# A change to a kernel

A Trainium2 kernel in raw Bass. Each change is traced through the code before it is run; then its result is given, and at the end why.

## The inputs

From the reference program:

~~~python
D_MODEL = 1024
BATCH = 1
SEQ = 256
DEPTH = 1
DEC_BATCH = 8
DEC_SEQ = 8
PAST_LEN = 2048
PAGE_SIZE = 128
MIX_WIDTH = D_MODEL
RET_WIDTH = MIX_WIDTH // 2
RET_HEADS = 4
RET_HEAD_DIM = RET_WIDTH // RET_HEADS
MLSTM_WIDTH = MIX_WIDTH - RET_WIDTH
MLSTM_HEADS = 4
MLSTM_HEAD_DIM = MLSTM_WIDTH // MLSTM_HEADS
CONV_WIDTH = 4
CHUNK = 128
ROPE_BASE = 10000.0
N_EXPERTS = 32
TOP_K = 4
D_FF = D_MODEL
SWIGLU_LIMIT = 7.0
SWIGLU_ALPHA = 1.702
EXPERT_BLOCK = 128
N_MOD = 6
EPS = 1e-6
PROJ_SIZES = (RET_WIDTH, RET_WIDTH, RET_WIDTH, RET_WIDTH, 2 * MLSTM_WIDTH, MLSTM_WIDTH, MLSTM_WIDTH, MLSTM_HEADS, MLSTM_HEADS)
PROJ_COLS = sum(PROJ_SIZES)
kernel_name = 'hybrid_retention_mlstm_moe_step'
_drawn_inputs = setup_inputs
def setup_inputs(seed: int = 0) -> dict:
    key = jax.random.key(seed)
    ks = iter(jax.random.split(key, 32))
    f32 = jnp.float32
    def nrm(shape, scale):
        return jax.random.normal(next(ks), shape, f32) * scale
    return {
        'x_prompt': nrm((BATCH, SEQ, D_MODEL), 1.0),
        'x_sample': nrm((DEC_BATCH, DEC_SEQ, D_MODEL), 1.0),
        'c_prompt': nrm((BATCH, D_MODEL), 1.0),
        'c_sample': nrm((DEC_BATCH, D_MODEL), 1.0),
        'state_ret': nrm((DEPTH, DEC_BATCH, RET_HEADS, RET_HEAD_DIM, RET_HEAD_DIM), 0.5),
        'state_mlstm_c': nrm((DEPTH, DEC_BATCH, MLSTM_HEADS, MLSTM_HEAD_DIM, MLSTM_HEAD_DIM), 0.5),
        'state_mlstm_n': nrm((DEPTH, DEC_BATCH, MLSTM_HEADS, MLSTM_HEAD_DIM), 0.5),
        'state_mlstm_m': nrm((DEPTH, DEC_BATCH, MLSTM_HEADS), 1.0),
        'state_conv': nrm((DEPTH, DEC_BATCH, CONV_WIDTH - 1, 2 * MLSTM_WIDTH), 1.0),
        'w_mod': nrm((DEPTH, D_MODEL, N_MOD * D_MODEL), 0.5 * D_MODEL ** -0.5),
        'b_mod': nrm((DEPTH, N_MOD * D_MODEL), 0.02),
        'g_mix': 1.0 + nrm((DEPTH, D_MODEL), 0.02),
        'g_ffn': 1.0 + nrm((DEPTH, D_MODEL), 0.02),
        'w_in': nrm((DEPTH, D_MODEL, PROJ_COLS), D_MODEL ** -0.5),
        'b_igate': nrm((DEPTH, MLSTM_HEADS), 0.1),
        'b_fgate': jnp.linspace(3.0, 6.0, MLSTM_HEADS, dtype=f32)[None, :] + nrm((DEPTH, MLSTM_HEADS), 0.1),
        'w_conv': nrm((DEPTH, CONV_WIDTH, 2 * MLSTM_WIDTH), CONV_WIDTH ** -0.5),
        'b_conv': nrm((DEPTH, 2 * MLSTM_WIDTH), 0.02),
        'g_ret': 1.0 + nrm((DEPTH, RET_HEADS, RET_HEAD_DIM), 0.02),
        'g_mlstm': 1.0 + nrm((DEPTH, MLSTM_HEADS, MLSTM_HEAD_DIM), 0.02),
        'w_out': nrm((DEPTH, MIX_WIDTH, D_MODEL), MIX_WIDTH ** -0.5),
        'w_router': nrm((DEPTH, D_MODEL, N_EXPERTS), D_MODEL ** -0.5),
        'b_router': nrm((DEPTH, N_EXPERTS), 0.01),
        'w_up': nrm((DEPTH, N_EXPERTS, D_MODEL, 2 * D_FF), D_MODEL ** -0.5),
        'b_up': nrm((DEPTH, N_EXPERTS, 2 * D_FF), 0.02),
        'w_down': nrm((DEPTH, N_EXPERTS, D_FF, D_MODEL), D_FF ** -0.5),
        'b_down': nrm((DEPTH, N_EXPERTS, D_MODEL), 0.02),
        'g_final': 1.0 + nrm((D_MODEL,), 0.02),
    }
def setup_inputs(seed=0):
    import zlib
    import numpy as np
    out = dict(_drawn_inputs(seed))
    spreads = {}
    factors = {'g_ffn': 3.414,
     'g_ret': 7.69,
     'g_mlstm': 8.0,
     'b_router': 5.831,
     'b_up': 8.0,
     'b_down': 33.583,
     'g_final': 9.349}
    for name, (base, spread) in spreads.items():
        noise = np.random.default_rng([zlib.crc32(name.encode()), seed]).standard_normal(out[name].shape)
        drawn = base * np.exp(spread * noise) if base else spread * noise
        out[name] = __import__('jax').numpy.asarray(drawn.astype(out[name].dtype))
    for name, factor in factors.items():
        out[name] = (out[name] * factor).astype(out[name].dtype)
    return out
~~~

## The kernel

This version passes the check below. Parts that the changes do not touch are left out, as marked.

~~~python
import numpy as np
import concourse.bass as bass
from concourse import mybir
from contextlib import ExitStack
D = 1024
KD = D // 128
SEQ, NSEQ, TS = 256, 8, 8
NTOK = SEQ + NSEQ * TS
NT = 3
ROWS = [128, 128, 64]
H = 4
HD = 128
# ... lines 13 to 23 left out
def constant_tables():
# ... lines 25 to 52 left out
    t["seqmask"] = ((i[:, None] // TS) == np.arange(NSEQ)[None, :]).astype(f)
# ... lines 54 to 59 left out
def gate_selectors():
    s = np.zeros((128, 4, NTOK), np.float32)
    cond = np.concatenate([np.zeros(SEQ, int), 1 + np.arange(NSEQ * TS) // TS])
# ... lines 63 to 65 left out
def build(nc, a):
# ... lines 67 to 72 left out
    with ctx:
        WORDS = 53200
        mem = ctx.enter_context(nc.sbuf_tensor("mem", [128, WORDS], F32))
        psum = ctx.enter_context(nc.psum_tensor("psum", [128, 8, 512], F32))
# ... lines 77 to 108 left out
        def K(name, *shape):
            v = tabs[name]
            return at(const_off[name], *(shape or (v.shape[1],)))
        ident = K("ident")
        ones = K("ones")
# ... lines 114 to 125 left out
        m0all = at(take(32), NSEQ, H)
        m0tok = at(take(4), 4)
        cdec = at(take(64), 2, 32)
        nT = at(take(64), 2, 32)
# ... lines 130 to 172 left out
        xpp = at(o, KD, 3 + SEQ); xps = at(o + KD * (3 + SEQ), KD, NSEQ, 3 + TS)
        o += KD * (3 + SEQ) + KD * NSEQ * (3 + TS)
# ... lines 175 to 191 left out
        S0_near = at(o, 2, NSEQ, HD + 1); brow = at(o, 512)
        o += 2 * NSEQ * (HD + 1)
        QM = at(o, 2, NSEQ, 72); QMF = at(o, 2, 576); o += 1152
# ... lines 195 to 198 left out
        km = at(o, NT, 512); o += 1536
        gtok = at(o, NT, 8); o += 24
        nrow = at(o, 128); o += 128
        mlS = at(o, H, NSEQ); o += 32
# ... lines 203 to 205 left out
        def S0(i):
            return S0_near[:, i] if i < 2 else at(2 * SLOT + (i - 2) * NSEQ * (HD + 1), NSEQ, HD + 1)
# ... lines 208 to 217 left out
        def S(name):
            if name not in sems:
                sems[name] = ctx.enter_context(nc.semaphore(name))
            return sems[name]
# ... lines 222 to 258 left out
            def step(ins):
                n[0] += 1
                ins.then_inc(S(name), 1)
                eng.wait_ge(S(name), n[0])
# ... lines 263 to 277 left out
        for n in range(4, 16):
# ... lines 279 to 281 left out
            elif c.startswith("mqk"):
# ... lines 283 to 285 left out
            else:
                OUTS += [f"{c}_{t}" for t in range(NT)]
                if c == "mv":
                    OUTS += [f"km{t}" for t in range(NT)] + ["conv0", "conv1"]
# ... lines 290 to 303 left out
        def _(sp):
# ... lines 305 to 307 left out
            def load_state(i):
                src = a["state_mlstm_c"] if i >= H else a["state_ret"]
                sp.dma_start(S0(i)[:, :, 0:HD], src[0][:, i % H].rearrange("b d e -> d b e"))\
                    .then_inc(S(f"S0_in{i}"), 16)
            for n in range(NCH):
# ... lines 313 to 316 left out
                if n == 14:
# ... lines 318 to 326 left out
                    sp.dma_start(gateF_s[0:64, :], a["gate_rows"][1:1 + NSEQ, D:2 * D].unsqueeze(1).to_broadcast([NSEQ, TS, D]))                        .then_inc(S("gates_in"), 16)
# ... lines 328 to 330 left out
                if n == 6:
# ... lines 332 to 340 left out
                    sp.dma_start(m0tok[0:NSEQ * TS, :], a["state_mlstm_m"][0].unsqueeze(1).to_broadcast([NSEQ, TS, H]))\
# ... lines 342 to 368 left out
            for i in range(2 * H):
                sp.wait_ge(S("carriedS"), i + 1)
                dst = a["c_s"] if i >= H else a["ret_s"]
                sp.dma_start(dst[0][:, i % H].rearrange("b d e -> d b e"), S0(i)[:, :, 0:HD]).then_inc(S("S0_out"), 16)
            sp.wait_ge(S("S0_out"), 16 * 2 * H)
            for c in (2, 3, 4, 5, 0, 1):
                if c < 4:
                    sp.wait_ge(used[c], USES[c])
                elif c == 5:
# ... lines 378 to 411 left out
        def _(pe):
# ... lines 413 to 448 left out
            def cumulate():
                pe.wait_ge(S("logf_ready"), 1)
                for t in range(NT):
                    n = ROWS[t]
                    tri = K("tri") if t < 2 else K("triS")
# ... lines 454 to 518 left out
            for n in range(4, 16):
# ... lines 520 to 566 left out
                if name == "mqk1":
# ... lines 568 to 579 left out
                    for t in range(NT):
                        last = pe.matmul(psum[0:ROWS[t], q % BANKS, 8 * t:8 * t + 8], lgTm[:, tok(t)],
                                         K("fold")[:, 0:8], start=True, stop=True)
                    last.then_inc(S("projected"), 1)
                if name == "mv":
                    pe.wait_ge(S("qk_ready"), 1)
                    for t in range(NT):
                        q = Q[f"km{t}"]
                        bank_free(q)
                        for h in range(H):
                            last = pe.transpose(psum[0:ROWS[t], q % BANKS, 128 * h:128 * h + 128],
                                                qkT[:, H + h, tok(t)], ident)
                        last.then_inc(S("projected"), 1)
                    pe.wait_ge(S("cbuf_ready"), 1)
                    for u in range(2):
                        q = Q[f"conv{u}"]
                        bank_free(q)
                        for k in range(4):
                            last = pe.transpose(psum[0:27, q % BANKS, 128 * k:128 * k + 128], cbuf[:, 4 * u + k, :], ident)
                        last.then_inc(S("projected"), 1)
                if name == "rg":
                    gate_rows()
                if name == "rv":
                    for h in range(2 * H):
                        src = (rq, rk)[h // H]
                        pe.wait_ge(S("rotated"), h // H + 1)
                        q = Q[f"rT{h}"]
                        bank_free(q)
                        for t in range(NT):
                            last = pe.transpose(psum[:, q % BANKS, tok(t)],
                                                src[0:ROWS[t], t, 128 * (h % H):128 * (h % H) + 128],
                                                ident[0:ROWS[t], 0:ROWS[t]])
                        last.then_inc(S("projected"), 1)
            def intra(g):
                kind, t = GROUPS[g]
                n = ROWS[t]
                w = HD + kind
# ... lines 617 to 622 stand in the diff
                                     start=True, stop=True)
                last.then_inc(S("intra_done"), 1)
            def inter_prompt(kind):
                w = HD + kind
                src = qkT if kind else rT
                pe.wait_ge(S("carried"), kind + 1)
                for h in range(H):
                    last = pe.matmul(psum[:, 4 + h // 2, 129 * (h % 2):129 * (h % 2) + w],
                                     src[:, h, tok(1)], Cst[:, kind, h, 0:w], start=True, stop=True)
                last.then_inc(S("inter_done"), 1)
            def state_prompt(g):
                kind, t = GROUPS[g]
                w = HD + kind
                kt = km if kind else rk
                pe.wait_ge(S("keys_ready"), 1 + kind)
                if g:
                    pe.wait_ge(S("carried"), g)
                for h in range(H):
                    v = vaug[:, t, h, :] if kind else rv[:, t, 128 * h:128 * h + 128]
                    last = pe.matmul(psum[:, 6 + h // 2, 129 * (h % 2):129 * (h % 2) + w],
                                     kt[:, t, 128 * h:128 * h + 128], v, start=True, stop=True)
                last.then_inc(S("state_done"), 1)
            def inter_sample(i):
                kind, h = divmod(i, H)
                w = HD + kind
                pe.wait_ge(S(f"S0_in{i}"), 16)
                if kind:
                    pe.wait_ge(S("ncol_ready"), h + 1)
                pe.wait_ge(S("qmask_ready"), i + 1)
                for j in range(4):
                    for v in range(2):
                        b = 4 * v + j
                        last = pe.matmul(psum[32 * v:32 * v + 32, 4 + h // 2, 129 * (h % 2):129 * (h % 2) + w],
                                         QMF[:, i % 2, 64 * b + 32 * v:64 * b + 32 * v + 32], S0(i)[:, b, 0:w],
                                         start=(j == 0), stop=(j == 3))
                last.then_inc(S("inter_done"), 1)
            def state_sample(i):
                kind, h = divmod(i, H)
                kt = km if kind else rk
                pe.wait_ge(S("vmask_ready"), i + 1)
                if i == 0:
                    pe.wait_ge(S("carried"), 4)
                elif i == 1:
                    pe.wait_ge(S("sT_ready"), 6)
                else:
                    pe.wait_ge(S("carriedS"), i - 1)
                for u in range(2):
# ... lines 670 to 679 stand in the diff
                intra(g)
                if g == 0:
                    pe.wait_ge(S("evacuated"), NQ)
                if GROUPS[g][1] == 1:
                    inter_prompt(GROUPS[g][0])
                if g:
                    scores(g + 1)
                state_prompt(g)
                late_mod_rows(g)
            intra(4)
# ... lines 690 to 702 stand in the diff
                    pe.wait_ge(S("evac2"), k - 1)
                for t in range(NT):
                    last = pe.transpose(psum[:, TURN_BANKS[k], tok(t)], y[0:ROWS[t], t, 128 * (k % H):128 * (k % H) + 128],
                                        ident[0:ROWS[t], 0:ROWS[t]])
                last.then_inc(S("proj2"), 1)
            for c in (0, 1):
                take_chunk(20 + c)
            def out_product(t, u, ks=range(KD)):
                i = 2 * t + u
                w = slot8((20 + u) % 4)
                if i >= 2:
                    pe.wait_ge(S("residual"), i - 1)
                for k in ks:
                    if t < 2:
                        last = pe.matmul(psum[:, 6 + u, :], hT[:, k, tok(t)], w[:, k, :],
                                         start=(k == 0), stop=(k == KD - 1))
                        continue
                    for v in range(2):
                        last = pe.matmul(psum[64 * v:64 * v + 64, 6 + u, 0:256], hT[:, k, tok(t)],
                                         w[:, k, 256 * v:256 * v + 256], start=(k == 0), stop=(k == KD - 1))
                if ks[-1] == KD - 1:
                    last.then_inc(S("outproj"), 1)
            def turn_normed(t):
                n = ROWS[t]
                pe.wait_ge(S("xn2_ready"), t + 1)
                if t:
                    pe.wait_ge(S("h2_ready"), t)
                for k in range(KD):
                    last = pe.transpose(flat(0, D)[:, 128 * k:128 * k + n], yfin[0:n, t, 128 * k:128 * k + 128],
                                        ident[0:n, 0:n])
                last.then_inc(S("xn2_turned"), 1)
            def route_tile(t):
                pe.wait_ge(S("h2_ready"), t + 1)
                if t:
                    pe.wait_ge(S("lgT_ready"), t)
# ... lines 738 to 742 left out
            def turn_logits(t):
# ... lines 744 to 747 left out
                pe.matmul(psum[0:n, 5, 32 * t:32 * t + 32], lgT[:, tok(t)], K("fold"), start=True, stop=True)\
# ... lines 749 to 786 left out
            pe.transpose(psum[0:32, 2, 0:128], nT[:, 1, :], ident)
# ... lines 788 to 1013 left out
        def _(act):
# ... lines 1015 to 1058 left out
            evac("nstate", [(nT[:, 0, :], psum[:, bq("nstate"), 0:32])])
# ... lines 1060 to 1065 left out
            def log_sigmoid():
                act.wait_ge(S("fabs_ready"), 1)
                fa = gt["fabs"].rearrange("p t h -> p (t h)")
                act.activation(fa, fa, ACT.Exp, scale=-1.0).then_inc(S("fexp"), 1)
# ... lines 1070 to 1079 left out
            for n in range(4, 16):
# ... lines 1081 to 1083 left out
                elif name.startswith("mqk"):
                    for m in range(4):
                        k = 4 * int(name[3:]) + m
                        p = psum[:, bq(f"{name}_{m}"), :]
                        evac(f"{name}_{m}", [(xpp[:, k, 3:], p[:, 0:SEQ]),
                                             (xps[:, k, :, 3:], p[:, SEQ:NTOK].rearrange("p (b t) -> p b t", b=NSEQ))])
# ... lines 1090 to 1125 left out
                if name == "mv":
                    for t in range(NT):
                        evac(f"km{t}", [(km[0:ROWS[t], t, :], bank(Q[f"km{t}"], ROWS[t]))])
# ... lines 1129 to 1133 left out
                if name == "rv":
                    for h in range(2 * H):
                        evac(f"rT{h}", [(rT[:, h, :], psum[:, bq(f"rT{h}"), 0:NTOK])])
                    decays(2)
                    act.wait_ge(S("exps_in"), 1)
                    for v in (gt["wint"].rearrange("p t h -> p (t h)"), gt["expm"].rearrange("p t h -> p (t h)"),
                              cdec[:, 1, :]):
                        act.activation(v, v, ACT.Exp)
                    act.activation(cdec[:, 0, 0:4], cdec[:, 0, 0:4], ACT.Exp).then_inc(S("exps_done"), 1)
                if name == "rg":
                    evac("gateA_s", [(gateA_s, bank(Q["gateA_s"]))])
                    act.wait_ge(S("evacuated"), Q["rg_2"] + 1)
                    for t in range(NT):
                        last = act.activation(rg[0:ROWS[t], t, :], rg[0:ROWS[t], t, :], ACT.Silu)
                    last.then_inc(S("gate_act"), 1)
            def late_rows(j):
                act.wait_ge(S("late_rows"), j + 1)
                act.copy(modr_late[:, j, :], psum[:, j % 2, 0:128]).then_inc(S("late_copied"), 1)
            def pair_view(bank0, w):
                return psum[:, bank0:bank0 + 2, 0:258].rearrange("p b (h e) -> p b h e", h=2)[:, :, :, 0:w]
            act.wait_ge(S("evacuated"), NQ)
            for t in range(NT):
                last = act.activation(mo[0:ROWS[t], t, :], mo[0:ROWS[t], t, :], ACT.Sigmoid)
            last.then_inc(S("gate_act"), 1)
            late_rows(0)
            act.wait_ge(S("intra_done"), 2)
            act.copy(comb[:, 1].rearrange("p (a h) e -> p a h e", a=2), pair_view(2, HD + 1)).then_inc(S("combined"), 1)
            act.wait_ge(S("state_done"), 2)
            act.wait_ge(S("gates_in"), 16 * GATES_IN)
            act.copy(Cst[:, 1].rearrange("p (a h) e -> p a h e", a=2), pair_view(6, HD + 1)).then_inc(S("carried"), 1)
            for j in range(1, 4):
                late_rows(j)
            act.dma_start(a["m_p"][0], gt["mt"][127:128, 1, :]).then_inc(S("state_out"), 16)
            act.dma_start(a["m_s"][0], gt["mt"][TS - 1:64:TS, 2, :]).then_inc(S("state_out"), 16)
            act.wait_ge(S("carried"), 3)
# ... lines 1169 to 1174 stand in the diff
            act.dma_start(x2[0:64, 2, :], a["x_sample"].rearrange("b t d -> (b t) d")).then_inc(S("x_in"), 16)
            def take_mixed(k):
                act.wait_ge(S("proj2"), k + 1)
                act.activation(hT[:, k, :], psum[:, TURN_BANKS[k], 0:NTOK], ACT.Copy, scale=parT[:, k, 31:32])\
                    .then_inc(S("evac2"), 1)
            for k in range(H):
                take_mixed(k)
            act.wait_ge(S("n_rows"), 1)
            act.copy(tmpB[0:32, 0, :], psum[0:32, 2, 0:128])
            act.copy(tmpB[0:4, 1, :], psum[0:4, 2, 128:256]).then_inc(S("n_copied"), 1)
            act.wait_ge(S("late_turned"), 1)
            act.copy(modT[:, 24:40, :], psum[:, 3, :].rearrange("p (t c) -> p t c", t=16)[:, :, 0:9])\
                .then_inc(S("late_in_place"), 1)
            for k in range(H, KD):
                take_mixed(k)
            act.wait_ge(S("n_copied"), 1)
            act.dma_start(a["n_s"][0].rearrange("b h d -> (b h) d"), tmpB[0:32, 0, :]).then_inc(S("state_out"), 16)
            act.dma_start(a["n_p"][0, 0], tmpB[0:4, 1, :]).then_inc(S("state_out"), 16)
            def square_half(t, u):
                i = 2 * t + u
                act.wait_ge(S("residual"), i + 1)
                act.wait_ge(S("squares"), 3 + i)
                act.activation(li[0:ROWS[t], u, :], x2[0:ROWS[t], t, 512 * u:512 * u + 512], ACT.Square,
                               accum_out=ss[0:ROWS[t], 3 + i:4 + i]).then_inc(S("squares"), 1)
            def copy_logits(t):
                act.wait_ge(S("routerT"), t + 1)
                act.copy(lgT[:, tok(t)], psum[:, 4, tok(t)]).then_inc(S("lgT_ready"), 1)
            def take_part(t, part):
                n = ROWS[t]
                if part == 0:
                    act.wait_ge(S("h2_rows"), t + 1)
                    src = rows_of(t)[0:n]
                else:
                    act.wait_ge(S(f"rest{part - 1}"), t + 1)
                    src = yfin[0:n, t, :]
# ... lines 1210 to 1242 left out
            def sigmoid(it, slots):
                n = 8 * slots
                act.wait_ge(S("gate_ready"), it + 1)
                act.activation(sg.rearrange("p u n -> p (u n)")[:, 0:n], gt_.rearrange("p u n -> p (u n)")[:, 0:n],
                               ACT.Sigmoid, scale=1.702).then_inc(S("sig_ready"), 1)
# ... lines 1248 to 1319 left out
        def _(pool):
# ... lines 1321 to 1329 left out
            pool.memset(cdec, 0.0)
            pool.memset(vaug[:, :, :, HD:HD + 1], 1.0).then_inc(S("zeroed"), 1)
            pool.wait_ge(S("zeroed"), 1)
            def rstd(out, src, scale):
                step(pool.tensor_scalar(out, src, scale, EPS, ALU.mult, ALU.add))
# ... lines 1335 to 1338 left out
            for k in range(KD):
                last = pool.tensor_copy(xps[:, k, :, 0:3], parT[:, k, 7:31].rearrange("p (b j) -> p b j", b=NSEQ))
            last.then_inc(S("xps_ready"), 1)
            pool.wait_ge(S("evacuated"), Q["mqk1_3"] + 1)
            pool.wait_ge(S("xps_ready"), 1)
            pool.tensor_copy(cbuf[:, :, 0:3], xpp[:, :, SEQ:SEQ + 3])
            for k in range(KD):
                last = pool.tensor_copy(cbuf[:, k, 3:27].rearrange("p (b j) -> p b j", b=NSEQ), xps[:, k, :, TS:TS + 3])
            last.then_inc(S("cbuf_ready"), 1)
            pool.wait_ge(S("cbuf_ready"), 1)
            pool.memset(h2p[64:128, :, 2, :], 0.0).then_inc(S("h2p_zero"), 1)
            pool.wait_ge(S("h2p_zero"), 1)
            def mask_queries(i):
                q = (qkT if i >= H else rT)[:, i % H, SEQ:NTOK].rearrange("p (b t) -> p b t", b=NSEQ)
                pool.tensor_copy(QM[:, i % 2, :, 0:TS], q).then_inc(S("qmask_ready"), 1)
            def mask_values(i):
                h = i % H
                v = vaug[0:64, 2, h, 0:HD] if i >= H else rv[0:64, 2, 128 * h:128 * h + 128]
                pool.tensor_tensor(vmask(i)[0:64, :, :], v.unsqueeze(1).to_broadcast([64, 4, HD]),
                                   K("quadmask")[0:64, :].unsqueeze(2).to_broadcast([64, 4, HD]),
                                   ALU.mult).then_inc(S("vmask_ready"), 1)
            def head_rstd(g):
                pool.wait_ge(S("moments"), g + 1)
                n = ROWS[GROUPS[g][1]]
                rstd(hr[0:n, :], mv2[0:n, :, 1], 1.0).then_inc(S("head_rstd"), 1)
            pool.wait_ge(S("evacuated"), Q["rT7"] + 1)
            mask_queries(0)
            mask_queries(1)
            pool.wait_ge(S("conv_out"), 32)
            mask_values(0)
            for g in range(4):
                head_rstd(g)
            pool.wait_ge(used[3], USES[3])
            for i in range(1, 2 * H):
                if i >= 2:
# ... lines 1374 to 1386 stand in the diff
            pool.tensor_copy(ones_bf, ones).then_inc(S("P_zero"), 1)
            pool.wait_ge(S("stateS_done"), 2 * H)
            pool.wait_ge(S("P_zero"), 1)
            pool.memset(bparts[32:64, :], 0.0).then_inc(S("bparts_zero"), 1)
            pool.wait_ge(S("bparts_zero"), 1)
            pool.wait_ge(S("bias_in"), 16)
            head_rstd(5)
            def split_bias(part):
                step(pool.tensor_copy(bias_parts[:, part, :], bias))
                first = (0, 64, 96)[part]
                if part < 2:
                    step(pool.tensor_tensor(bias, bias, bias_parts[:, part, :], ALU.subtract))
                for q in range(4):
                    pool.dma_start(bparts[first:first + NE, 768 * q:768 * q + 768],
                                   bias_parts[32 * q:32 * q + 32, part, :]).then_inc(S("bparts_in"), 16)
            def row_rstd(t):
                pool.wait_ge(S("squares"), 5 + 2 * t)
                n = ROWS[t]
                r = rs[0:n, t:t + 1]
                step(pool.tensor_scalar(r, ss[0:n, 3 + 2 * t:4 + 2 * t], ss[0:n, 4 + 2 * t:5 + 2 * t], 1.0 / D,
                                        ALU.add, ALU.mult))
                step(pool.tensor_scalar(r, r, EPS, None, ALU.add))
                pool.tensor_tensor(r, r, halves[0:n, 0:1], ALU.pow).then_inc(S("rstd_ready"), 1)
                pool.wait_ge(S("rstd_ready"), 2 + t)
            for t in range(NT):
                row_rstd(t)
                for part in ((0, 1), (2,), ())[t]:
                    split_bias(part)
            pool.wait_ge(S("h2_rows"), NT)
            pool.memset(G, 0.0)
            pool.wait_ge(S("residual"), 6)
            pool.memset(yd, 0.0).then_inc(S("yd_zero"), 1)
            def bias_column(e):
                col = bass.ds(e, 1) if not isinstance(e, int) else slice(e, e + 1)
                return K("biasrow")[:, col].to_broadcast([128, 128])
# ... lines 1422 to 1451 left out
        def _(dve):
            step = chained(dve, "dve_step")
            TT, TSC, STT = dve.tensor_tensor, dve.tensor_scalar, dve.scalar_tensor_tensor
# ... lines 1455 to 1458 left out
            def modulate():
                step(STT(coefA, modT[:, 8:16, :], 1.0, parT[:, :, 5:6].to_broadcast([128, KD, 9]), ALU.add, ALU.mult))
                def seqs(v):
                    return v[:, :, SEQ:NTOK].rearrange("p k (b t) -> p k b t", b=NSEQ)
                def cols(v):
                    return v.unsqueeze(3).to_broadcast([128, KD, NSEQ, TS])
                step(TT(seqs(hT), seqs(xnT), cols(coefA[:, :, 1:9]), ALU.mult))
                shift = cols(modT[:, 0:8, 1:9])
                for k in range(KD):
                    TT(seqs(hT)[:, k], seqs(hT)[:, k], shift[:, k], ALU.add)
                    TSC(hT[:, k, 0:SEQ], xnT[:, k, 0:SEQ], coefA[:, k, 0:1], modT[:, k, 0:1], ALU.mult, ALU.add)\
# ... lines 1470 to 1474 left out
            for j in range(4):
                for k in range(KD):
                    wj = parT[:, k, j:j + 1]
                    outs = (qkT[:, k, 0:SEQ], qkT[:, k, SEQ:NTOK].rearrange("p (b t) -> p b t", b=NSEQ))
                    ins = (xpp[:, k, j:j + SEQ], xps[:, k, :, j:j + TS])
                    for y, x in zip(outs, ins):
                        if j == 0:
                            last = TSC(y, x, wj, parT[:, k, 4:5], ALU.mult, ALU.add)
                        else:
                            last = STT(y, x, wj, y, ALU.mult, ALU.add)
# ... lines 1485 to 1491 left out
            def rotate(m, name, z):
                for t in range(NT):
# ... lines 1494 to 1496 left out
                    cos = K("cos", NT, 64)[0:n, t, :]
                    sin = K("sin", NT, 64)[0:n, t, :].unsqueeze(1).to_broadcast([n, H, 64])
# ... lines 1499 to 1503 left out
                    last = TT(v[:, :, 1, :], ta[0:n, :, 1, :], tb[0:n, :, 1, :], ALU.add)
# ... lines 1505 to 1511 left out
            TT(gt["ipre"], gtok[:, :, 0:4], igf[:, 0:4].unsqueeze(1).to_broadcast([128, NT, H]), ALU.add)
            step(TT(gt["fpre"], gtok[:, :, 4:8], igf[:, 4:8].unsqueeze(1).to_broadcast([128, NT, H]), ALU.add))
            STT(gt["fabs"], gt["fpre"], -1.0, gt["fpre"], ALU.mult, ALU.max).then_inc(S("fabs_ready"), 1)
            dve.wait_ge(S("fexp"), 1)
            TSC(gt["fabs"], gt["fabs"], 1.0, None, ALU.add).then_inc(S("fabs_ready"), 1)
            dve.wait_ge(S("fexp"), 2)
            STT(gt["fpre"], gt["fpre"], 0.0, gt["fabs"], ALU.min, ALU.subtract).then_inc(S("logf_ready"), 1)
# ... lines 1519 to 1528 left out
            for t in range(NT):
                n = ROWS[t]
                mask, maskT = (K("mask"), K("maskT")) if t < 2 else (K("maskS"), K("maskST"))
                diagonal(g_[0:n, t, :], n).then_inc(S("diag_ready"), 1)
                if t == 1:
                    TT(gt["mprev"][:, 1, :], gt["mlast"][:, 0, :], gt["btot"][:, 0, :], ALU.add)
# ... lines 1535 to 1540 left out
                step(TT(tbv, psum[0:n, 6, 0:H * n].rearrange("p (h j) -> p h j", h=H),
                        mask[0:n, 0:n].unsqueeze(1).to_broadcast([n, H, n]), ALU.add))
                step(dve.reduce_max(M_[0:n, t, :], tbv, X))
                step(TT(M_[0:n, t, :], M_[0:n, t, :], gt["mprev"][0:n, t, :], ALU.max))
                TT(gt["mt"][0:n, t, :], b_[0:n, t, :], M_[0:n, t, :], ALU.add)
# ... lines 1546 to 1557 left out
            TT(cdec[:, 0, 0:4], gt["mprev"][:, 1, :], gt["mlast"][:, 1, :], ALU.subtract)
            TT(cdec[:, 1, :].rearrange("p (b h) -> p b h", h=H), m0all, mlS.rearrange("p h b -> p b h"),
# ... lines 1560 to 1562 left out
            def weigh_scores(g):
# ... lines 1564 to 1567 left out
                if g:
                    dve.wait_ge(S("intra_done"), g)
                sc = psum[0:n, g % 2, 0:H * n].rearrange("p (h i) -> p h i", h=H)
                if kind:
                    STT(sT[0:n, :, 0:n], sc, SCALE, Wm[0:n, t, :, 0:n], ALU.mult, ALU.mult).then_inc(S("sT_ready"), 1)
                else:
                    dec = K("decT", H, 128) if t < 2 else K("decTS", H, 64)
                    TT(sT[0:n, :, 0:n], sc, dec[0:n], ALU.mult).then_inc(S("sT_ready"), 1)
            dve.wait_ge(S("evacuated"), Q["rT7"] + 1)
            for t in range(NT):
                n = ROWS[t]
                v = rk[0:n, t, :].rearrange("p (h d) -> p h d", h=H)
                last = TT(v, v, K("kdec", NT, H)[0:n, t, :].unsqueeze(2).to_broadcast([n, H, HD]), ALU.mult)
            last.then_inc(S("keys_ready"), 1)
            dve.wait_ge(S("W_done"), NT)
            TSC(gt["wk"][:, 0:2, :].unsqueeze(3), Wm[:, 0:2, :, 127:128], SCALE, None, ALU.mult)
            step(dve.reduce_sum(gt["wk"][0:64, 2, :], Wm[0:64, 2, :, TS - 1:64:TS], X))
            step(TSC(gt["wk"][0:64, 2, :], gt["wk"][0:64, 2, :], SCALE, None, ALU.mult))
            for t in range(NT):
                n = ROWS[t]
                v = km[0:n, t, :].rearrange("p (h d) -> p h d", h=H)
                last = TT(v, v, gt["wk"][0:n, t, :].unsqueeze(2).to_broadcast([n, H, HD]), ALU.mult)
            last.then_inc(S("keys_ready"), 1)
            dve.wait_ge(S("exps_done"), 1)
            def carry(g, heads=range(H)):
                kind, t = GROUPS[g]
                n = ROWS[t]
                w = HD + kind
                def carry_prompt():
                    dve.wait_ge(S("state_done"), g + 1)
                    cs = Cst[:, kind].rearrange("p (a h) e -> p a h e", a=2)[:, :, :, 0:w]
                    if t == 0:
                        dve.tensor_copy(cs, pair_view(6, 128, w)).then_inc(S("carried"), 1)
                        return
                    dve.wait_ge(S("inter_done"), kind + 1)
                    for h in range(H):
                        dec = float(np.exp(lg[h] * np.float32(128))) if kind == 0 else cdec[:, 0, h:h + 1]
                        last = STT(Cst[:, kind, h, 0:w], Cst[:, kind, h, 0:w], dec,
                                   psum[:, 6 + h // 2, 129 * (h % 2):129 * (h % 2) + w], ALU.mult, ALU.add)
                    last.then_inc(S("carried"), 1)
                def carry_samples():
                    for h in heads:
                        i = kind * H + h
                        dve.wait_ge(S("stateS_done"), i + 1)
                        first = 6 * (1 - i % 2)
                        ps = psum[:, first:first + 2, :].rearrange("p a (b e) -> p (a b) e", e=HD)
                        s0 = S0(i)[:, :, 0:HD]
# ... lines 1615 to 1630 stand in the diff
                w = HD + kind
                dve.wait_ge(S("intra_done"), g + 1)
                cv = comb[0:n, g % 2].rearrange("p (a h) e -> p a h e", a=2)[:, :, :, 0:w]
                if t == 0:
                    dve.tensor_copy(cv, pair_view(2, n, w)).then_inc(S("combined"), 1)
                else:
                    dve.wait_ge(S("inter_done"), (kind + 1) if t == 1 else 2 + H * (kind + 1))
                    dec = gt["wint"][0:n, t, :] if kind else K("qdec", NT, H)[0:n, t, :]
                    step(TT(cv, pair_view(4, n, w), dec.rearrange("p (a h) -> p a h", a=2).unsqueeze(3)
                            .to_broadcast([n, 2, 2, w]), ALU.mult))
                    TT(cv, cv, pair_view(2, n, w), ALU.add).then_inc(S("combined"), 1)
            def norm_start(g):
                kind, t = GROUPS[g]
                n = ROWS[t]
                w = HD + kind
                y = comb[0:n, g % 2, :, 0:HD]
                dve.wait_ge(S("combined"), g + 1)
                if kind:
                    den = comb[0:n, g % 2, :, HD]
                    d = stat[0:n, 4:8]
                    step(STT(d, den, -1.0, den, ALU.mult, ALU.max))
                    step(TT(d, d, gt["expm"][0:n, t, :], ALU.max))
                    step(dve.reciprocal(d, d))
                    step(TT(y, y, d.unsqueeze(2).to_broadcast([n, H, HD]), ALU.mult))
                for h in range(H):
                    last = dve.bn_stats(stat[0:n, 16 + 6 * h:22 + 6 * h], comb[0:n, g % 2, h, 0:HD])
                step(last)
                if g:
                    dve.wait_ge(S("head_rstd"), g)
                for h in range(H):
                    last = dve.bn_aggr(mv2[0:n, h, :], stat[0:n, 16 + 6 * h:22 + 6 * h])
                last.then_inc(S("moments"), 1)
            def norm_end(g):
                kind, t = GROUPS[g]
                n = ROWS[t]
                w = HD + kind
                dve.wait_ge(S("head_rstd"), g + 1)
                for h in range(H):
                    last = TSC(nrm[0:n, h, :], comb[0:n, g % 2, h, 0:HD], mv2[0:n, h, 0:1], hr[0:n, h:h + 1],
                               ALU.subtract, ALU.mult)
                step(last)
                if g < 2:
                    dve.wait_ge(S("gate_act"), kind + 1)
                z = (mo if kind else rg)[0:n, t, :].rearrange("p (h d) -> p h d", h=H)
                TT(z, nrm[0:n], z, ALU.mult).then_inc(S("y_ready"), 1)
            dve.wait_ge(S("gates_in"), 16 * GATES_IN)
            weigh_scores(0)
            combine(0)
            weigh_scores(1)
            carry(0)
            norm_start(0)
            norm_end(0)
            weigh_scores(2)
            norm_start(1)
            combine(2)
            carry(2)
            norm_end(1)
            weigh_scores(3)
            norm_start(2)
            combine(3)
            carry(3)
            norm_end(2)
            weigh_scores(4)
            norm_start(3)
            weigh_scores(5)
# ... lines 1696 to 1701 stand in the diff
            carry(5, range(1))
            norm_end(4)
            carry(5, range(1, H))
            combine(5)
            norm_start(5)
            norm_end(5)
            dve.wait_ge(S("late_in_place"), 1)
            step(STT(coefF, modT[:, 32:40, :], 1.0, parT[:, :, 6:7].to_broadcast([128, KD, 9]), ALU.add, ALU.mult))
            step(dve.memset(pos, 0.0))
            dve.wait_ge(S("x_in"), 64)
            def residual(t, u):
                n = ROWS[t]
                dve.wait_ge(S("outproj"), 2 * t + u + 1)
                cols = slice(512 * u, 512 * u + 512)
                xs, gated = x2[0:n, t, cols], yfin[0:n, t, cols]
                if t < 2:
                    step(TT(gated, psum[0:n, 6 + u, :], gateA_p[:, cols], ALU.mult))
                else:
                    for v in range(2):
                        last = TT(gated[:, 256 * v:256 * v + 256], psum[64 * v:64 * v + 64, 6 + u, 0:256],
                                  gateA_s[64 * v:64 * v + 64, 256 * u:256 * u + 256], ALU.mult)
                    step(last)
                TT(xs, xs, gated, ALU.add).then_inc(S("residual"), 1)
            def normalise(t):
                n = ROWS[t]
                dve.wait_ge(S("rstd_ready"), 2 + t)
                TSC(yfin[0:n, t, :], x2[0:n, t, :], rs[0:n, t:t + 1], None, ALU.mult).then_inc(S("xn2_ready"), 1)
            def modulate_tile(t):
                dve.wait_ge(S("xn2_turned"), t + 1)
                src = flat(0, D).rearrange("p (k s) -> p k s", k=KD)
                if t < 2:
                    for k in range(KD):
                        last = TSC(hT[:, k, tok(t)], src[:, k, :], coefF[:, k, 0:1], modT[:, 24 + k, 0:1],
                                   ALU.mult, ALU.add)
                    last.then_inc(S("h2_ready"), 1)
                    return
                def seqs(v):
                    return v.rearrange("p k (b t) -> p k b t", b=NSEQ)
                def cols(v):
                    return v.unsqueeze(3).to_broadcast([128, KD, NSEQ, TS])
                dst = seqs(hT[:, :, SEQ:NTOK])
                step(TT(dst, seqs(src[:, :, 0:64]), cols(coefF[:, :, 1:9]), ALU.mult))
                TT(dst, dst, cols(modT[:, 24:32, 1:9]), ALU.add).then_inc(S("h2_ready"), 1)
# ... lines 1745 to 1752 left out
            def choose(t):
                n = ROWS[t]
                dve.wait_ge(S("logits"), t + 1)
                TT(logit[0:n, t, :], psum[0:n, 5, 32 * t:32 * t + 32], brout[0:n, :], ALU.add)\
# ... lines 1757 to 1767 left out
                for k in range(4):
                    if k == 0:
                        last = TSC(route[0:n, t, :], K("eidx")[0:n, :], idxf[0:n, t, 0:1], None, ALU.is_equal)
                    else:
                        last = STT(route[0:n, t, :], K("eidx")[0:n, :], idxf[0:n, t, k:k + 1], route[0:n, t, :],
                                   ALU.is_equal, ALU.add)
# ... lines 1774 to 1803 left out
            def one_hot(r, e, i):
                if not isinstance(i, int) or i > 0:
                    dve.wait_ge(S("gathered"), i)
                sl = K("slots")[:, bass.ds(r * 128, 128)] if not isinstance(r, int) else \
                    K("slots")[:, r * 128:r * 128 + 128]
# ... lines 1809 to 1812 left out
            def weighted(r, e, slots, turned):
# ... lines 1814 to 1816 left out
                sl = K("slots")[:, bass.ds(r * 128, 128)] if first is None else K("slots")[:, first:first + slots]
# ... lines 1818 to 1825 left out
            def swiglu(it, slots):
# ... lines 1827 to 1839 left out
                STT(l_, l_, 1.0, g_, ALU.add, ALU.mult).then_inc(S("lin_gated"), 1)
# ... lines 1841 to 1858 left out
            def add_scattered(it):
                for t in range(NT):
# ... lines 1861 to 1863 left out
                    TT(v, v, src, ALU.add).then_inc(S("added"), 1)
            def finish(its):
                finish_step = chained(dve, "finish_step")
                finish_step(dve.tensor_copy(acc[0:64, 2, 512:D], acc[64:128, 2, 0:512]))
                for t in LAST_ORDER:
# ... lines 1869 to 1871 left out
                    finish_step(TT(x2[0:n, t, :], x2[0:n, t, :], acc[0:n, t, :], ALU.add))
# ... lines 1873 to 1887 left out
                TT(x2[0:64, 2, :], x2[0:64, 2, :], acc[0:64, 2, :], ALU.add).then_inc(S("x3_ready"), 1)
                for t in range(2):
                    dve.wait_ge(S("last_scattered"), 2 + t)
                    TT(x2[:, t, :], x2[:, t, :], flat(2 + 2 * t, D), ALU.add).then_inc(S("x3_ready"), 1)
                dve.wait_ge(S("gfin_in"), 16)
                for i, t in enumerate(LAST_ORDER):
                    n = ROWS[t]
                    dve.wait_ge(S("rstd3"), i + 1)
                    STT(x2[0:n, t, :], x2[0:n, t, :], rs[0:n, t:t + 1], gfin.rearrange("p u n -> p (u n)")[0:n, :],
# ... lines 1897 to 1939 left out
_OUTS = [("y_prompt", (1, SEQ, D)), ("y_sample", (NSEQ, TS, D)),
         ("ret_p", (1, 1, H, HD, HD)), ("c_p", (1, 1, H, HD, HD)), ("n_p", (1, 1, H, HD)), ("m_p", (1, 1, H)),
         ("conv_p", (1, 1, 3, D)),
         ("ret_s", (1, NSEQ, H, HD, HD)), ("c_s", (1, NSEQ, H, HD, HD)), ("n_s", (1, NSEQ, H, HD)),
         ("m_s", (1, NSEQ, H)), ("conv_s", (1, NSEQ, 3, D))]
# ... lines 1945 to 1975 left out
~~~

## The check

Each version is built for the chip and then run in the instruction-level simulator with its race detector on. The run must end, and the outputs must be finite and agree with the reference within bounds. A version can fail by a data race, a semaphore race, a deadlock, NaN or inf, wrong values, a read of memory that it has not written, or a refusal by the build. The simulator fills memory that was never written with NaN and refuses most reads of bytes that still belong to an earlier tile. The race detector takes semaphore waits and drains, with what follows from them, as order. Queue order serves between TensorE's matmuls and transposes, except in the row-tile case below; on another engine it does not order a compute instruction's write after an earlier compute instruction's read, whatever the distance. It also counts as data races, when nothing orders them, two engines on one PSUM bank and 32-partition quadrant, reads included; two matmuls from different row tiles of one tiling mode into one bank and quadrant; and two Pool instructions in which different Q7 cores both read or both write the same 16 partitions, the cores being counted from each operand's start partition. A wait on an engine's compute instruction covers its earlier compute instructions. Most reads of SBUF or PSUM bytes last written under another tensor's name are refused, padding included.

## Change 1, to the kernel above

~~~diff
--- before.py
+++ after.py
@@ -617,6 +617,8 @@
                 pe.wait_ge(S("sT_ready"), g + 1)
                 if g:
                     pe.wait_ge(S("combined"), g)
+                if g == 4:
+                    normaliser_samples()
                 for h in range(H):
                     v = vaug[0:n, t, h, :] if kind else rv[0:n, t, 128 * h:128 * h + 128]
                     last = pe.matmul(psum[0:n, 2 + h // 2, 129 * (h % 2):129 * (h % 2) + w], sT[0:n, h, 0:n], v,
@@ -670,10 +672,12 @@
                     rows = slice(32 * u, 32 * u + 32)
                     last = pe.matmul(psum[:, 6 * (1 - i % 2) + u, :], kt[rows, 2, 128 * h:128 * h + 128],
                                      vmask(i)[rows].rearrange("p b e -> p (b e)"), start=True, stop=True)
-                return last
-            def normaliser_sample(h):
-                return pe.matmul(psum[:, 2 + h % 2, 384 + NSEQ * h:384 + NSEQ * h + NSEQ],
-                                 km[0:64, 2, 128 * h:128 * h + 128], K("seqmask")[0:64, :], start=True, stop=True)
+                last.then_inc(S("stateS_done"), 1)
+            def normaliser_samples():
+                pe.wait_ge(S("keys_ready"), 2)
+                for h in range(H):
+                    pe.matmul(psum[:, 2, 384 + NSEQ * h:384 + NSEQ * h + NSEQ],
+                              km[0:64, 2, 128 * h:128 * h + 128], K("seqmask")[0:64, :], start=True, stop=True)
             pe.wait_ge(S("evacuated"), Q["mo_1"] + 1)
             pe.wait_ge(S("W_in"), NT)
             for g in range(4):
@@ -690,13 +694,13 @@
             scores(5)
             for i in range(H):
                 inter_sample(i)
-                state_sample(i).then_inc(S("stateS_done"), 1)
-            for h in range(H):
-                state_sample(H + h)
-                if h == 0:
-                    intra(5)
-                inter_sample(H + h)
-                normaliser_sample(h).then_inc(S("stateS_done"), 1)
+                state_sample(i)
+            state_sample(H)
+            intra(5)
+            inter_sample(H)
+            for i in range(H + 1, 2 * H):
+                inter_sample(i)
+                state_sample(i)
             def turn_mixed(k):
                 y = (rg, mo)[k // H]
                 if k >= 4:
@@ -1169,6 +1173,13 @@
             act.dma_start(a["ret_p"][0, 0].rearrange("h d e -> d h e"), Cst[:, 0, :, 0:HD]).then_inc(S("state_out"), 16)
             act.wait_ge(S("carried"), 4)
             act.dma_start(a["c_p"][0, 0].rearrange("h d e -> d h e"), Cst[:, 1, :, 0:HD]).then_inc(S("state_out"), 16)
+            for h in range(1, H):
+                act.wait_ge(S("inter_done"), 2 + H + h + 1)
+                s0 = S0(H + h)[:, :, 0:HD]
+                for b in range(NSEQ):
+                    last = act.activation(s0[:, b, :], s0[:, b, :], ACT.Copy,
+                                          scale=cdec[:, 1, H * b + h:H * b + h + 1])
+                last.then_inc(S("decayed"), 1)
             act.wait_ge(S("qmask_ready"), 2 * H)
             act.dma_start(bias, a["biases"]).then_inc(S("bias_in"), 16)
             act.dma_start(x2[:, 0:2, :], a["x_prompt"][0].rearrange("(t p) d -> p t d", p=128)).then_inc(S("x_in"), 16)
@@ -1374,13 +1385,14 @@
                     pool.wait_ge(S("stateS_done"), i - 1)
                 mask_values(i)
                 if i >= 2:
+                    pool.wait_ge(S("inter_done"), 2 + i - 1)
                     mask_queries(i)
                 if i >= H:
                     pool.wait_ge(S(f"S0_in{i}"), 16)
                     pool.tensor_copy(S0(i)[:, :, HD:HD + 1],
                                      nT[:, 0, :].rearrange("p (b h) -> p b h", h=H)[:, :, i - H:i - H + 1])\
                         .then_inc(S("ncol_ready"), 1)
-                if i == H:
+                if i == H + 2:
                     head_rstd(4)
             pool.memset(P, 0.0)
             pool.tensor_copy(tri_bf, K("tri"))
@@ -1615,16 +1627,21 @@
                         if kind == 0:
                             dec = float(np.exp(lg[h] * np.float32(TS)))
                             last = STT(s0, s0, dec, ps, ALU.mult, ALU.add)
+                        elif h == 0:
+                            dve.wait_ge(S("inter_done"), 2 + H + 1)
+                            for b in range(NSEQ):
+                                last = STT(s0[:, b, :], s0[:, b, :], cdec[:, 1, H * b:H * b + 1], ps[:, b, :],
+                                           ALU.mult, ALU.add)
                         else:
-                            for b in range(NSEQ):
-                                STT(s0[:, b, :], s0[:, b, :], cdec[:, 1, H * b + h:H * b + h + 1], ps[:, b, :],
-                                    ALU.mult, ALU.add)
-                            def nh(k):
-                                return nT[:, k, :].rearrange("p (b h) -> p b h", h=H)[:, :, h]
-                            step(TT(nh(1), nh(0), cdec[:, 1, :].rearrange("p (b h) -> p b h", h=H)[:, :, h], ALU.mult))
-                            last = TT(nh(1), nh(1), psum[:, 2 + h % 2, 384 + NSEQ * h:384 + NSEQ * h + NSEQ], ALU.add)
+                            dve.wait_ge(S("decayed"), h)
+                            last = TT(s0, s0, ps, ALU.add)
                         last.then_inc(S("carriedS"), 1)
                 carry_prompt() if t < 2 else carry_samples()
+            def carry_normalisers():
+                dve.wait_ge(S("intra_done"), 5)
+                step(TT(nT[:, 1, :], nT[:, 0, :], cdec[:, 1, :], ALU.mult))
+                n1 = nT[:, 1, :].rearrange("p (b h) -> p h b", h=H)
+                step(TT(n1, n1, psum[:, 2, 384:384 + H * NSEQ].rearrange("p (h b) -> p h b", h=H), ALU.add))
             def combine(g):
                 kind, t = GROUPS[g]
                 n = ROWS[t]
@@ -1696,6 +1713,7 @@
             carry(4, range(2))
             norm_end(3)
             carry(4, range(2, H - 1))
+            carry_normalisers()
             combine(4)
             carry(4, range(H - 1, H))
             norm_start(4)
~~~

### Trace

1. Hunks in order.
 - PE `intra(g)`: at g == 4 it calls `normaliser_samples()` after its waits.
 - PE `state_sample` increments `stateS_done` itself. `normaliser_samples` waits `keys_ready` 2 and writes bank 2, columns 384 to 415, for all heads.
 - PE order: for i = 0..3 inter then state; then state(4), `intra(5)`, inter(4); then inter then state for 5, 6, 7.
 - ACT: for h = 1..3, S0(4+h) is scaled in place by `cdec[:, 1, ...]`, incrementing the new semaphore `decayed`.
 - Pool: a wait on `inter_done` before `mask_queries(i)`; `head_rstd(4)` moves from i == 4 to i == 6.
 - DVE: `carry_samples` kind 1 splits into h == 0 (STT with `inter_done` 7) and h >= 1 (one add after `decayed`).
 - DVE: new `carry_normalisers`, called between `carry(4, range(2, H - 1))` and `combine(4)`.

2. Is bank 2 free when the normalisers write it? `intra(4)` first waits `sT_ready` 5 and `combined` 4. The fourth `combined` increment is `combine(3)`, which read banks 2 and 3; the earlier three are complete as well. The writes cover all 128 partitions, and that read is finished. `km` is final at `keys_ready` 2, incremented after the weighted-key loop. `normaliser_samples` is defined before the call `intra(4)` runs, although after `intra` itself.

3. Does `intra(4)` destroy the normalisers? It writes columns 129*(h%2) to at most 257, rows 0 to 63, with `start=True`. The Trainium skill's PSUM page says such a matmul clears has_written bits over the bank and the written quadrants, not data. Columns 384 to 415 keep their values, and nothing accumulates onto them. Each normaliser matmul is its own start/stop group. Their K is 64 and `intra(4)`'s K is 64, both from partition 0, so no pair of row tiles meets in the bank.

4. The DVE reader: `dve.wait_ge(S("intra_done"), 5)`. Increment 5 is on the last matmul of `intra(4)`, behind the normalisers in PE order. After it PE writes bank 1 (`scores(5)`), banks 4 and 5 (inter), and banks 6,7 or 0,1 (state). Bank 2 is next written by `intra(5)`, which waits `combined` 5. That is incremented by `combine(4)`, which follows `carry_normalisers` on DVE; both of its instructions are stepped. No collision follows.

5. Values of the normaliser. `nT[:, 1, :]` = `nT[:, 0, :]` * `cdec[:, 1, :]`, both in (b h) order. The view `"p (b h) -> p h b"` gives [128, 4, 8]; PSUM column 384 + 8h + b gives the same. For h=2, b=5: nT column 22 receives PSUM column 405, written by head 2 with `seqmask` column 5. One PSUM input and one SBUF input is legal on DVE. `nT[:, 0]` comes from ACT's "nstate" evacuation and `cdec` from the exponentials; both are under `dve.wait_ge(S("exps_done"), 1)`. The first TT is stepped before the second reads its output. The later transpose of `nT[:, 1, :]` has its waits left out; any wait on a later DVE increment covers this now earlier write.

6. `inter_done` counts: two prompt increments, then inter_sample(i) makes 3 + i.
 - Pool, i=2: waits 3, inter(0), the previous user of QM[0].
 - Pool, i=6: waits 7, inter(4), needed since state(4) now signals before inter(4).
 - Pool, i=7: waits 8, inter(5).
 - ACT, h=1: waits 8, inter(5); h=3 waits 10, inter(7).
 - DVE, h=0: waits 7, inter(4).
 Each names exactly the reader whose operand is overwritten.

7. ACT's scaling. S0(5) was loaded under `S0_in5`, which PE waited for before inter(5), so the DMA is ordered too. The copy touches columns 0 to 127, while Pool's `ncol` copy writes column 128. Scale index H*b+h matches (b h); h=1, b=7 is column 29. `cdec` was exponentiated by ACT itself, so same-engine visibility needs an order: ACT has waited `carried` 4, and DVE incremented that after waiting `exps_done`, so the exponentials are complete. The eight activations touch disjoint b, and the last one's increment covers the earlier ones. A [128,1] scale operand with Copy is a form the activation instruction takes.

8. DVE h >= 1: `stateS_done` i+1 and `decayed` h, then `TT(s0, s0, ps, ALU.add)`. `decayed` counts 1, 2, 3 for h = 1, 2, 3. `ps` is [128, 8, 128] over two whole banks, as for kind 0. The result is s0*c + ps, equal to the old STT. SP's store waits `carriedS` i+1, set by the add, and that add came after ACT's writes.

9. State banks. i=4 writes 6,7 after `carriedS` 3 (i=2 read). i=5 writes 0,1 after `carriedS` 4. i=6 waits 5, i=7 waits 6. Two banks per sample by parity, so each waits for sample i-2 exactly. `vmask(i)` for i >= 2 waits `stateS_done` i-1, which is state(i-2); the count is now one per sample, 8 in all, satisfying the final `2 * H`. Banks 4 and 5: inter(4) still follows `intra(5)`, hence `combine(4)`'s read.

10. Does the moved `head_rstd(4)` make a cycle? `norm_end(4)` needs `head_rstd` 5, after Pool's trip i=6. That trip needs `stateS_done` 5, `inter_done` 7, `S0_in6` and `moments` 5.
 - state(4) needs `carriedS` 3 and `vmask_ready` 5: before `combine(4)` on DVE, and Pool i=4.
 - `intra(5)` needs `combined` 5; `combine(4)` needs `inter_done` 6, which is inter(3), ahead of state(4) on PE.
 - inter(4) needs `ncol_ready` 1 and `qmask_ready` 5, both Pool i=4.
 - `moments` 5 comes from `norm_start(4)`, which needs `head_rstd` 4 and, ahead of it, `carry(4, 3)`, state(3).
 - Pool i=5 needs `stateS_done` 4 and `inter_done` 6.
 None waits on `norm_end(4)`. DVE's `carry(5, range(1))` also needs only state(4) and inter(4). The load for `S0_in6` is partly on left-out lines; the stores waiting `carriedS` come after the printed chunk loop.

11. The tail: state(6) needs `carriedS` 5, given before `norm_end(4)`. state(7) needs `carriedS` 6, which needs `decayed` 1, hence inter(5). inter(7) needs Pool i=7, which waits `stateS_done` 6, state(5). ACT h=3 then proceeds, and `combine(5)` finds `inter_done` 10. ACT's later `qmask_ready` 8 and the DMAs into `bias` and `x2` are issued after inter(7), later than before; nothing in the loop waits for them.

12. Buffers whose release leaned on the old order: `hr` and `mv2`. `head_rstd(4)` writes `hr` after `moments` 5, which follows `norm_end(3)` on DVE, its last reader. `norm_start(5)` waits `head_rstd` 5 before rewriting `mv2`. `memset(P, 0.0)` after the Pool loop sits behind `stateS_done` 6 as before, and additionally behind `inter_done` 8. The address of `P` is left out.

13. Weighing: no fault found. The riskiest new access is ACT's in-place write of S0(4+h), shared with PE's read, DVE's add and the DMA; `act.wait_ge(S("inter_done"), 2 + H + h + 1)` and `dve.wait_ge(S("decayed"), h)` close it. The next riskiest is the bank 2 columns surviving `intra(4)`, closed by disjoint columns and `intra_done` 5. The remaining doubt lies in unseen waits and aliases. The forecast is a pass.

Verdict before the run: it passes the check (chance of passing: 88 in 100).

### Result

The version passed the check. It also gave the right result on a Trainium2 chip.

## Why change 1 passed

A near version failed with a data race:

~~~text
PsumBankConflict: PSUM bank conflict (core 0): DVE READ(psum) and the earlier PE WRITE(psum) both use PSUM bank 4, partitions 0-31, and nothing orders them: the earlier instruction is PE instruction #926 and engine DVE is only synchronized with PE instructions through #917.
Prior Instruction I-1480 :  PE Matmult out=[dt.float32@psum_set+2048:[[4096, 32], [1, 129]]] in=[dt.float32@mem_set+10643:[[53200, 128], [1, 129]], dt.float32@mem_set+18640:[[53200, 128], [1, 32]]] start_tensor_calc=False stop_tensor_calc=True tile_size=(128, 32) tile_position=(0, 0) 
[cut]
~~~

From that version to this one:

~~~diff
--- before.py
+++ after.py
@@ -696,9 +696,10 @@
                 inter_sample(i)
                 state_sample(i)
-            for h in range(H):
-                inter_sample(H + h)
-                state_sample(H + h)
-                if h == 0:
-                    intra(5)
+            state_sample(H)
+            intra(5)
+            inter_sample(H)
+            for i in range(H + 1, 2 * H):
+                inter_sample(i)
+                state_sample(i)
             def turn_mixed(k):
                 y = (rg, mo)[k // H]
@@ -1173,5 +1174,5 @@
             act.wait_ge(S("carried"), 4)
             act.dma_start(a["c_p"][0, 0].rearrange("h d e -> d h e"), Cst[:, 1, :, 0:HD]).then_inc(S("state_out"), 16)
-            for h in range(H):
+            for h in range(1, H):
                 act.wait_ge(S("inter_done"), 2 + H + h + 1)
                 s0 = S0(H + h)[:, :, 0:HD]
@@ -1385,4 +1386,5 @@
                 mask_values(i)
                 if i >= 2:
+                    pool.wait_ge(S("inter_done"), 2 + i - 1)
                     mask_queries(i)
                 if i >= H:
@@ -1626,6 +1628,11 @@
                             dec = float(np.exp(lg[h] * np.float32(TS)))
                             last = STT(s0, s0, dec, ps, ALU.mult, ALU.add)
+                        elif h == 0:
+                            dve.wait_ge(S("inter_done"), 2 + H + 1)
+                            for b in range(NSEQ):
+                                last = STT(s0[:, b, :], s0[:, b, :], cdec[:, 1, H * b:H * b + 1], ps[:, b, :],
+                                           ALU.mult, ALU.add)
                         else:
-                            dve.wait_ge(S("decayed"), h + 1)
+                            dve.wait_ge(S("decayed"), h)
                             last = TT(s0, s0, ps, ALU.add)
                         last.then_inc(S("carriedS"), 1)
~~~

The easiest place to break is bank 4 between `combine(4)` and `inter_sample(H)`. `combine(4)` waits `inter_done` 6, then reads banks 4 and 5. The waits in `inter_sample(4)` are `S0_in4`, `ncol_ready` 1 and `qmask_ready` 5, and none of them covers that read. What keeps it right is the order `state_sample(H)`, `intra(5)`, `inter_sample(H)`: `intra(5)` holds PE at `pe.wait_ge(S("combined"), g)`, count 5, which `combine(4)` gives after its reads.

The near version issued `inter_sample(H + h)` before `intra(5)`. Its message names a PE write at `psum_set+2048`, which is 4 * 512 and so bank 4 column 0, 129 columns wide with stop set. That matches `inter_sample(4)` at v = 0, j = 3: only kind 1 has 129 columns, and h = 1 would start at column 129. The DVE reader is likely `combine(4)`, since its wait covers PE only through `inter_sample(3)`. The unchanged kernel also had `intra(5)` ahead of `inter_sample(H)`.

The deciding rule is in the message and on the PSUM page: two engines on one bank and 32-partition quadrant need an order between them, reads included. The PSUM page says the chip raises an error and does not stall; the near version on a chip: not run.

The trace in hindsight. The forecast was right. Step 9 decided it with "inter(4) still follows `intra(5)`, hence `combine(4)`'s read", though only in one sentence, and step 13 ranked other accesses as riskiest. The counts recompute: `inter_done` 3 + i after sample i, 8 and 10 for ACT's h = 1 and 3, `carriedS` 3 for state(4), PSUM column 405. Steps 5, 10 and 12 leaned on left-out lines: the waits before the transpose of `nT[:, 1, :]`, the load behind `S0_in6`, and the address of `P`. The simulator pass settles these for the checker on this version, and the right result on the chip is separate evidence for that run.

To carry over. When per-sample matmuls are reordered around a call whose semaphore wait guards a PSUM bank they also write, check that the first writer of the bank still comes after that wait, since its own waits may not cover the previous reader.
